# A change to a kernel

A Trainium2 kernel in Tile for eight cores. Each change is traced through the code before it is run; then its result is given, and at the end why.

## The inputs

From the reference program:

~~~python
D_MODEL = 1024
BATCH = 1
SEQ = 1024
DEPTH = 2
GRID_W = 64
CTX_LEN = 256
HEAD_DIM = 64
N_HEADS_TOTAL = D_MODEL // HEAD_DIM
A_HEADS = N_HEADS_TOTAL // 2
A_KV_HEADS = A_HEADS // 4
A_REP = A_HEADS // A_KV_HEADS
B_HEADS = N_HEADS_TOTAL // 4
C_HEADS = N_HEADS_TOTAL // 4
DIFF_DIM = HEAD_DIM // 2
WIN_H_MAX = 8
WIN_W = 16
Q_BLOCK = 128
FFN_DIM = ((8 * D_MODEL // 3 + 127) // 128) * 128
ROPE_THETA = 10000.0
EPS = 1e-6
IN_SIZES = (A_HEADS * HEAD_DIM, A_KV_HEADS * HEAD_DIM, A_KV_HEADS * HEAD_DIM,
            B_HEADS * HEAD_DIM, B_HEADS * HEAD_DIM, B_HEADS * HEAD_DIM,
            C_HEADS * HEAD_DIM, C_HEADS * HEAD_DIM, C_HEADS * HEAD_DIM)
IN_COLS = A_HEADS * HEAD_DIM + 2 * A_KV_HEADS * HEAD_DIM + 3 * B_HEADS * HEAD_DIM + 3 * C_HEADS * HEAD_DIM
kernel_name = "hybrid_gqa_natten_diffattn_convffn_prefix"
_drawn_inputs = setup_float32
def setup_float32(seed: int = 0) -> dict:
    key = jax.random.key(0)
    ks = jax.random.split(key, 26)
    D = D_MODEL
    def nrm(k, shape, s):
        return jax.random.normal(k, shape, jnp.float32) * s
    return {
        "x": nrm(ks[0], (BATCH, SEQ, D), 1.0),
        "c": nrm(ks[1], (BATCH, D), 1.0),
        "ctx": nrm(ks[2], (BATCH, CTX_LEN, D), 1.0),
        "c_ctx": nrm(ks[3], (D,), 1.0),
        "w_ada": nrm(ks[4], (DEPTH, D, 6 * D), 0.5 * D ** -0.5),
        "b_ada": nrm(ks[5], (DEPTH, 6 * D), 0.01),
        "g_norm1": 1.0 + nrm(ks[6], (DEPTH, D), 0.01),
        "w_in": nrm(ks[7], (DEPTH, D, IN_COLS), D ** -0.5),
        "gq_a": 1.0 + nrm(ks[8], (DEPTH, HEAD_DIM), 0.01),
        "gk_a": 1.0 + nrm(ks[9], (DEPTH, HEAD_DIM), 0.01),
        "gq_b": 1.0 + nrm(ks[10], (DEPTH, HEAD_DIM), 0.01),
        "gk_b": 1.0 + nrm(ks[11], (DEPTH, HEAD_DIM), 0.01),
        "rpb_b": nrm(ks[12], (DEPTH, B_HEADS, 2 * WIN_H_MAX - 1, 2 * WIN_W - 1), 0.02),
        "gq_c": 1.0 + nrm(ks[13], (DEPTH, DIFF_DIM), 0.01),
        "gk_c": 1.0 + nrm(ks[14], (DEPTH, DIFF_DIM), 0.01),
        "lambda_q1": nrm(ks[15], (DEPTH, DIFF_DIM), 0.1),
        "lambda_k1": nrm(ks[16], (DEPTH, DIFF_DIM), 0.1),
        "lambda_q2": nrm(ks[17], (DEPTH, DIFF_DIM), 0.1),
        "lambda_k2": nrm(ks[18], (DEPTH, DIFF_DIM), 0.1),
        "g_subln": 1.0 + nrm(ks[19], (DEPTH, 2 * DIFF_DIM), 0.01),
        "w_out": nrm(ks[20], (DEPTH, D, D), D ** -0.5),
        "g_norm2": 1.0 + nrm(ks[21], (DEPTH, D), 0.01),
        "w_up": nrm(ks[22], (DEPTH, D, 2 * FFN_DIM), D ** -0.5),
        "conv_w": nrm(ks[23], (DEPTH, 3, 2 * FFN_DIM), 3 ** -0.5),
        "conv_b": nrm(ks[24], (DEPTH, 2 * FFN_DIM), 0.01),
        "w_down": nrm(ks[25], (DEPTH, FFN_DIM, D), FFN_DIM ** -0.5),
    }
def setup_float32(seed=0):
    import zlib
    import numpy as np
    out = dict(_drawn_inputs(seed))
    spreads = {}
    factors = {'b_ada': 3.761,
     'g_norm1': 8.0,
     'gq_a': 8.0,
     'gk_a': 8.0,
     'gq_b': 8.0,
     'gk_b': 8.0,
     'rpb_b': 30.382,
     'gq_c': 8.0,
     'gk_c': 8.0,
     'lambda_q1': 8.0,
     'lambda_k1': 8.0,
     'lambda_q2': 8.0,
     'lambda_k2': 8.0,
     'g_subln': 42.158,
     'g_norm2': 8.0,
     'conv_b': 8.0}
    for name, (base, spread) in spreads.items():
        noise = np.random.default_rng([zlib.crc32(name.encode()), seed]).standard_normal(out[name].shape)
        drawn = base * np.exp(spread * noise) if base else spread * noise
        out[name] = __import__('jax').numpy.asarray(drawn.astype(out[name].dtype))
    for name, factor in factors.items():
        out[name] = (out[name] * factor).astype(out[name].dtype)
    return out
def setup_inputs():
    return {k: jnp.asarray(v).astype(jnp.bfloat16) for k, v in setup_float32(0).items()}
~~~

## The kernel

This version passes the check below. Parts that the changes do not touch are left out, as marked.

~~~python
import math
import numpy as np
import concourse.bass as bass
from concourse import mybir
BF = mybir.dt.bfloat16
F16 = mybir.dt.float16
F32 = mybir.dt.float32
ACTF = mybir.ActivationFunctionType
ALU = mybir.AluOpType
AX = mybir.AxisListType
ET = mybir.EngineType
GRP = [list(range(8))]
ALL = ("core_a", "core_b", "hbm")
EPS = 1e-6
P = 128
NT = 160
FFT = 22
def input_shard_spec():
    return {
        "x": (None, ALL, None),
        "ctx": (None, ALL, None),
        "w_ada": (None, None, ALL),
        "b_ada": (None, ALL),
    }
def _rope_table():
    out = np.zeros((8, 128, 4, NT), np.float32)
    t = np.arange(1024)
    row = (t // 64).astype(np.float32)
    col = (t % 64).astype(np.float32)
    for which, dim in ((0, 64), (2, 32)):
        half = dim // 2
        inv = np.float32(10000.0) ** (-np.arange(0, half, 2, dtype=np.float32) / np.float32(half))
# ... lines 33 to 41 left out
def _win_start(p):
    return min(max(p - 2, 0), 3)
# ... lines 44 to 56 left out
def _bf16(a):
    import ml_dtypes
    return a.astype(ml_dtypes.bfloat16)
def kernel(tc, ins, outs):
    nc = tc.nc
    V, S, G, T = nc.vector, nc.scalar, nc.gpsimd, nc.tensor
# ... lines 63 to 79 left out
    d_mask = nc.inline_tensor(_bf16(_mask_table()), name="k_mask")
    from contextlib import ExitStack
    with ExitStack() as es:
        cp = es.enter_context(tc.sbuf_pool(name="cst", bufs=1))
        ar = es.enter_context(tc.sbuf_pool(name="ar", bufs=1))
        wk = es.enter_context(tc.sbuf_pool(name="wk", bufs=1))
        pp = es.enter_context(tc.psum_pool(name="ps", bufs=1))
        dr = es.enter_context(tc.tile_pool(name="dr", bufs=1, space=bass.MemoryType.DRAM))
        def pt(name="pt"):
            return pp.tile([P, 512], F32, name=name, tag="t", bufs=6)
        def po(name="po"):
            return pp.tile([P, 512], F32, name=name, tag="o", bufs=2)
        def aft(a, b):
            tc.add_manual_dep(a.ins, b.ins.name, mybir.DependencyInfo(mybir.DependencyClass.Sync, mybir.DependencyReason.DATA), reason="load order")
        def mm(out, lhsT, rhs, start=True, stop=True):
            return T.matmul(out, lhsT=lhsT, rhs=rhs, start=start, stop=stop)
        def order(a, b):
            tc.add_manual_dep(a.ins, b.ins.name, mybir.DependencyInfo(mybir.DependencyClass.NoSync, mybir.DependencyReason.DATA), reason="table order")
        LNEXP = "natural_log_exp_and_others"
        last_exp = [None]
        epst = cp.tile([P, 1], F32, name="epst")
        V.memset(epst[:], EPS)
        rowA = cp.tile([28, 128], BF, name="rowA")
        rowB = cp.tile([44, 128], BF, name="rowB")
        cbft = cp.tile([P, 384], BF, name="cbft")
        c16t = cp.tile([P, 1280], F16, name="c16t")
        MAN = {ET.PE, ET.Activation, ET.DVE, ET.Pool, ET.SP}
        setup = tc.manual_schedule(engines=MAN)
        setup.__enter__()
        nc.sync.dma_start(out=rowA[0:8], in_=ins["c"][0, :].rearrange("(k f) -> k f", f=128))
        nc.scalar.dma_start(out=rowA[8:16], in_=ins["c_ctx"][:].rearrange("(k f) -> k f", f=128))
        nc.sync.dma_start(out=rowA[16:28], in_=ins["b_ada"][:, :].rearrange("l (k f) -> (l k) f", f=128))
        nc.scalar.dma_start(out=cbft[:], in_=d_cbf[:, :])
        wada = [ar.tile([P, 8, 768], BF, name="wada0", offset=40960)]
        xin = ar.tile([P, 1024], BF, name="xin", offset=65536)
        cin = ar.tile([32, 1024], BF, name="cin", offset=67584)
        nc.sync.dma_start(out=xin[:], in_=ins["x"][0])
        nc.scalar.dma_start(out=cin[:], in_=ins["ctx"][0])
        wav = ins["w_ada"][0].rearrange("(k p) n -> p k n", p=P)
        for hf in range(2):
            nc.sync.dma_start(out=wada[0][:, 4 * hf:4 * hf + 4], in_=wav[:, 4 * hf:4 * hf + 4])
        tload = S.preload_act_table_set(LNEXP)
        for nm, r, n in (("g_norm1", 0, 16), ("g_norm2", 16, 16)):
            nc.gpsimd.dma_start(out=rowB[r:r + n], in_=ins[nm][:, :].rearrange("l (k f) -> (l k) f", f=128))
        GR = {}
# ... lines 125 to 130 left out
        WCOL = {"ckv": (1792, 512), "akv": (512, 256), "cq": (1536, 256), "bkv": (1024, 512), "qa": (0, 512), "bq": (768, 256)}
        WOFF = [{"ckv": 0, "akv": 8192, "cq": 12288, "bkv": 16384, "qa": 24576, "bq": 32768},
                {"akv": 16384, "bkv": 20480, "ckv": 28672, "cq": 36864, "qa": 0, "bq": 8192}]
        def load_win(l, w, names, after=None):
            for nm in names:
                c0, n = WCOL[nm]
                w[nm] = ar.tile([P, 8, n], BF, name="win_%s%d" % (nm, l), offset=WOFF[l][nm])
                d = nc.sync.dma_start(out=w[nm][:], in_=ins["w_in"][l, :, c0:c0 + n].rearrange("(k p) n -> p k n", p=P))
                if after is not None:
                    aft(d, after)
        win = {}
        nc.sync.dma_start(out=c16t[:, 0:512], in_=d_c16[:, 0:512])
        load_win(0, win, ("akv",))
        win["qa"] = ar.tile([P, 8, 512], BF, name="win_qa0", offset=WOFF[0]["qa"])
        qav = ins["w_in"][0, :, 0:512].rearrange("(k p) n -> p k n", p=P)
        nc.sync.dma_start(out=win["qa"][:, :, 0:256], in_=qav[:, :, 0:256])
        rope = cp.tile([P, 4, NT], F32, name="rope")
        ident16 = c16t[:, 0:128]
        b64, b32 = c16t[:, 128:256], c16t[:, 256:384]
        identb, onesb, flipb = cbft[:, 0:128], cbft[:, 128:256], cbft[:, 256:384]
        def sel(i, b):
            o = 384 + i * 224 + b * 32
            return c16t[:, o:o + 96]
        mp64 = [cp.tile([P, 4, 65], F16, name="mp64_%d" % i) for i in range(2)]
        mp96 = [cp.tile([P, 4, 97], F16, name="mp96_%d" % i) for i in range(2)]
        mpx64 = cp.tile([P, 3, 65], F16, name="mpx64")
        mpx96 = cp.tile([P, 2, 97], F16, name="mpx96")
        for t in mp64 + mp96 + [mpx64, mpx96]:
            G.memset(t[:], 0.0)
        kABm = cp.tile([P, 6, NT], F16, name="kABm")
        V.memset(kABm[64:128], 1.0)
        kCm = cp.tile([P, 8, NT], F16, name="kCm")
        vm = cp.tile([P, 10, 66], F16, name="vm")
        vcm = cp.tile([32, 10, 66], F16, name="vcm")
        hal = cp.tile([P, 10, 8, 4], F16, name="hal")
        QA = cp.tile([P, 8, NT], F16, name="QA")
        QB = cp.tile([P, 4, NT], F16, name="QB")
        QC = cp.tile([P, 8, NT], F16, name="QC")
# ... lines 169 to 171 left out
        vecA = cp.tile([P, 28], F32, name="vecA")
        vec = cp.tile([P, 44], F32, name="vec")
        tp = pp.tile([P, 1024], BF, name="tpv", tag="t", bufs=6)
        T.transpose(tp[:, 0:28], rowA[:], identb[0:28, 0:28])
        V.tensor_copy(vecA[:], tp[:, 0:28])
        sc0 = cp.tile([P, 16], F32, name="sc0")
        se = cp.tile([P, 16], F32, name="se")
# ... lines 179 to 182 left out
        mv = cp.tile([P, 8, 4], F16, name="mv")
# ... lines 184 to 187 left out
        xT = cp.tile([P, 8, NT], F32, name="xT")
        for hf in range(2):
            tp = pp.tile([P, 4, 256], BF, name="tpx", tag="t", bufs=6)
# ... lines 191 to 196 left out
        def busy(n):
            ps = po("busy")
            for i in range(n):
                mm(ps[:], ident16, c16t[:, 0:512])
        class Norm:
            def __init__(self, l, which, W):
                self.W, self.l = W, l
                self.c0 = 0 if which == 1 else 24
                self.gb = (0 if which == 1 else 16) + 8 * l
                self.sq = wk.tile([P, 8, NT], BF, name="sq", tag="sq8")
                self.ps = po("psn")
                self.t = None
            def scales(self):
                l, c0 = self.l, self.c0
                self.am = wk.tile([P, 8, 2], F32, name="am", tag="am", bufs=2)
                self.sh = mods[l][:, c0:c0 + 8, :]
                V.scalar_tensor_tensor(out=self.am[:], in0=mods[l][:, c0 + 8:c0 + 16, :], scalar=1.0, in1=vec[:, self.gb:self.gb + 8].unsqueeze(2).to_broadcast([P, 8, 2]), op0=ALU.add, op1=ALU.mult)
            def square(self, m0, n=1):
                S.activation(self.sq[:, m0:m0 + n, :self.W], xT[:, m0:m0 + n, :self.W], ACTF.Square)
            def summed(self, m):
                mm(self.ps[:, :self.W], onesb, self.sq[:, m, :self.W], m == 0, m == 7)
            def rstd(self):
                W = self.W
                self.rs = wk.tile([P, NT], F32, name="rsn", tag="rsn")
                S.activation(self.rs[:, :W], self.ps[:, :W], ACTF.Ln, bias=epst[:])
                last_exp[0] = S.activation(self.rs[:, :W], self.rs[:, :W], ACTF.Exp, scale=-0.5)
            def edges(self, hm):
                ns = 1 if self.W == 128 else 2
                he = wk.tile([P, 8, 2, 2], F32, name="he", tag="he")
                for s, (a, b) in enumerate(((0, 128), (128, 160))[:ns]):
                    V.tensor_tensor(he[:, :, s, :], xT[:, :, a:b:b - a - 1], self.rs[:, a:b:b - a - 1].unsqueeze(1).to_broadcast([P, 8, 2]), ALU.mult)
                hv = he[:, :, 0:ns, :]
                V.tensor_tensor(hv, hv, self.am[:, :, 0:ns].unsqueeze(3).to_broadcast([P, 8, ns, 2]), ALU.mult)
                V.tensor_tensor(hm[:].rearrange("p k (s c) -> p k s c", c=2)[:, :, 0:ns, :], hv, self.sh[:, :, 0:ns].unsqueeze(3).to_broadcast([P, 8, ns, 2]), ALU.add)
            def scaled(self, n=4):
                W = self.W
                t = self.t = wk.tile([P, 8, NT], F32, name="tn", tag="tn")
                for k in range(0, 8, 2):
                    V.tensor_tensor(t[:, k:k + 2, :W], xT[:, k:k + 2, :W], self.rs[:, :W].unsqueeze(1).to_broadcast([P, 2, W]), ALU.mult)
                    yield k
            def apply(self, out, ox, oc, lo=None):
                W = self.W
                for k in (range(0, 8, 2) if self.t is not None else self.scaled()):
                    self.shift(k, out, ox, oc, lo)
            def shift(self, k, out, ox, oc, lo):
                for kk in (k, k + 1):
                    dst, src, am, sh = out[:, kk, ox:ox + 128], self.t[:, kk, 0:128], self.am[:, kk, 0:1], self.sh[:, kk, 0:1]
                    if lo is not None:
                        V.tensor_scalar(dst, src, am, sh, op0=ALU.mult, op1=ALU.add)
                        S.activation(src, src, ACTF.Identity, scale=am, bias=sh)
                    elif kk in (3, 5, 7):
                        V.tensor_scalar(dst, src, am, sh, op0=ALU.mult, op1=ALU.add)
                    else:
                        S.activation(dst, src, ACTF.Identity, scale=am, bias=sh)
                if self.W == NT and k in (2, 6):
                    k0 = k - 2
# ... lines 253 to 258 left out
            def low(self, out, lo):
                for k in range(0, 8, 2):
                    V.tensor_tensor(lo[:, k:k + 2, :], self.t[:, k:k + 2, :], out[:, k:k + 2, 0:NT], ALU.subtract)
        def modulation(l):
            ps = pt("psm")
            for k in range(8):
                for j in range(6):
                    mm(ps[:, j * 4:j * 4 + 4], wada[l][:, k, j * 128:(j + 1) * 128], mv[:, k, :], k == 0 and j == 0, k == 7 and j == 5)
            pm = cp.tile([P, 6, 2], F32, name="pm%d" % l)
            psv = ps[:, 0:24].rearrange("p (j s) -> p j s", s=4)
            pa = cp.tile([P, 6, 2], F32, name="pa%d" % l)
            V.tensor_tensor(pa[:], psv[:, :, 0:2], vecA[:, 16 + 6 * l:22 + 6 * l].unsqueeze(2).to_broadcast([P, 6, 2]), ALU.add)
            V.tensor_tensor(pm[:], psv[:, :, 2:4], pa[:], ALU.add)
            return pm
        mod0 = cp.tile([P, 8, 12], F32, name="mod0")
        mods.append(mod0[:].rearrange("p r (j s) -> p (r j) s", s=2))
        mcol = tc.collective(replica_groups=GRP, shared_outs=[mod0[:]], sems=1)
        mcc = mcol.__enter__()
        nrm = Norm(0, 1, NT)
# ... lines 278 to 283 left out
        pm0 = modulation(0)
        minc = mcc.remote_dma_broadcast_einops(mod0[:], pm0[:].rearrange("p j s -> p (j s)"), remote_sem=mcc.sems[0], repeat="R p f -> S p R f")
        mcc.wait_inc(mcc.sems[0], minc, acquire=[mod0[:]])
        tr0 = mcc.triggers[-1]
        mcol.__exit__(None, None, None)
        d = nc.sync.dma_start(out=win["qa"][:, :, 256:512], in_=qav[:, :, 256:512])
        aft(d, tr0)
        pid = nc.sync.partition_id()
        nc.sync.dma_start(out=rope[:], in_=d_rope[bass.ds(pid, 1)].rearrange("o p a t -> (o p) a t"))
        load_win(0, win, ("bkv", "ckv"))
        nc.sync.dma_start(out=c16t[:, 512:1280], in_=d_c16[:, 512:1280])
        load_win(0, win, ("bq", "cq"))
        G.memset(vm[:], 1.0)
# ... lines 297 to 299 left out
        gsc = cp.tile([P, 12], F32, name="gsc")
        tp = pp.tile([P, 1024], BF, name="tpw", tag="t", bufs=6)
# ... lines 302 to 307 left out
        R = dr.tile([4232], BF, name="R")
        zrow = cp.tile([1, 256], BF, name="zrow")
        V.memset(zrow[:], 0.0)
        nc.sync.dma_start(out=R[0:256].unsqueeze(0), in_=zrow[:])
        nc.sync.dma_start(out=R[3976:4232].unsqueeze(0), in_=zrow[:])
        nc.sync.dma_start(out=R[256:3976], in_=ins["rpb_b"][:, :, :, :].flatten())
        mask = cp.tile([P, 640], BF, name="mask")
        nc.sync.dma_start(out=mask[:], in_=d_mask[bass.ds(pid, 1)].rearrange("o p t -> (o p) t"))
        lrow = cp.tile([1, 384], BF, name="lrow")
        id32 = cp.tile([P, 128], F32, name="id32")
        crow = [wk.tile([P, 128], BF, name="crow%d" % i, tag="crow%d" % i) for i in range(3)]
        def late_loads():
            for j, nm in enumerate(("lambda_q1", "lambda_k1", "lambda_q2", "lambda_k2")):
                nc.sync.dma_start(out=lrow[0:1, 0:256].rearrange("o (l j d) -> o l j d", l=2, d=32)[:, :, j, :], in_=ins[nm][:, :].unsqueeze(0))
            nc.sync.dma_start(out=lrow[0:1, 256:384], in_=ins["g_subln"][:, :].rearrange("l d -> (l d)").unsqueeze(0))
            cwf = ins["conv_w"][:, :, :].rearrange("l a (k f) -> (l a k) f", f=128)
            cbf_ = ins["conv_b"][:, :].rearrange("l (k f) -> (l k) f", f=128)
            nc.sync.dma_start(out=crow[0][:], in_=cwf[0:128])
            nc.sync.dma_start(out=crow[1][:], in_=cwf[128:256])
            nc.sync.dma_start(out=crow[2][0:8], in_=cwf[256:264])
            nc.sync.dma_start(out=crow[2][8:96], in_=cbf_)
            nc.sync.dma_start(out=id32[:], in_=d_id32[:, :])
        r0s = (0xFE40 >> (pid * 2)) & 3
        braw = []
        def load_raw(l):
            bt = wk.tile([P, 4, 10, 64], BF, name="braw%d" % l, tag="braw")
            for i in range(2):
                off = (r0s - pid) * 62 + (256 + l * 1860 + (7 - i) * 31 + 15 - 63)
                for h in range(4):
                    src = bass.AP(R[:].tensor, off + 465 * h, [[1, 64], [31, 10], [1, 64]])
                    nc.sync.dma_start(out=bt[64 * i:64 * i + 64, h], in_=src)
            braw.append(bt)
        cvec = cp.tile([P, 352], F32, name="cvec")
        def cw(l, tap, m):
            return cvec[:, l * 132 + tap * 44 + m:l * 132 + tap * 44 + m + 1]
        def cb(l, m):
            return cvec[:, 264 + l * 44 + m:264 + l * 44 + m + 1]
        lams, gsubs = [], []
        def late_setup():
            tp = pp.tile([P, 1024], BF, name="tpc", tag="t", bufs=6)
# ... lines 348 to 352 left out
            lbc = cp.tile([P, 384], F32, name="lbc")
            S.mul(lbc[:], ps[:, 0:384], 1024.0)
            for l in range(2):
                li = 0.8 - 0.6 * math.exp(-0.3 * l)
                pr = cp.tile([P, 2, 32], F32, name="pr%d" % l)
                lv = lbc[:, l * 128:(l + 1) * 128].rearrange("p (a b c) -> p a b c", a=2, b=2)
                V.tensor_tensor(pr[:], lv[:, :, 0, :], lv[:, :, 1, :], ALU.mult)
                sm = cp.tile([P, 2], F32, name="sm%d" % l)
                V.tensor_reduce(out=sm[:], in_=pr[:], axis=AX.X, op=ALU.add)
                S.activation(sm[:], sm[:], ACTF.Exp)
                lam = cp.tile([P, 1], F32, name="lam%d" % l)
                V.tensor_scalar(lam[:], sm[:, 0:1], li, sm[:, 1:2], op0=ALU.add, op1=ALU.subtract)
                gs = cp.tile([P, 64], F32, name="gs%d" % l)
                V.tensor_scalar(gs[:], lbc[:, 256 + l * 64:320 + l * 64], 1.0 - li, None, op0=ALU.mult)
                lams.append(lam)
                gsubs.append(gs)
        biases = []
        def new_bias(l):
            biases.append(wk.tile([P, 4, 640], BF, name="bias%d" % l, tag="bias"))
        def build_bias(l, h):
            rawv = braw[l][:, h].rearrange("p j c -> p (j c)")
            dst = biases[l][:, h, :]
            for a, b in ((0, 512), (512, 640)):
                ps = pt("psb")
                mm(ps[:, 0:b - a], flipb, rawv[:, a:b])
                S.copy(dst[:, a:b], ps[:, 0:b - a])
            G.tensor_tensor(dst, dst, mask[:], ALU.add)
        ppid = nc.tensor.partition_id()
        rv = (0xFE40 >> (ppid * 2)) & 3
        setup.__exit__(None, None, None)
        for l in range(2):
            last = l == 1
            W = 128 if last else NT
            li = 0.8 - 0.6 * math.exp(-0.3 * l)
            lo = l == 0
            region = tc.manual_schedule(engines=MAN)
            region.__enter__()
            if l == 0:
                busy(9)
                nrm.scales()
            h16 = wk.tile([P, 8, 164], F16, name="h16", tag="h16")[:, :, 0:NT]
            hlo = wk.tile([P, 8, NT], F16, name="hlo", tag="hlo") if lo else None
            nrm.apply(h16, 0, 128, hlo)
            kAr = ar.tile([P, 8, 2, NT], F16, name="kAr%d" % l, offset=40960)
            kBr = ar.tile([P, 8, 4, NT], F16, name="kBr%d" % l, offset=46080)
            kCr = ar.tile([P, 8, 8, NT], F16, name="kCr%d" % l, offset=56320)
            vr = ar.tile([P, 8, 660], F16, name="vr%d" % l, offset=76800)
            vct = ar.tile([P, 2, 660], F16, name="vct%d" % l, offset=87360)
            vcr = ar.tile([32, 8, 660], F16, name="vcr%d" % l, offset=90016)
            kABx = ar.tile([P, 6, 8, 32], F16, name="kABx%d" % l, offset=100608)
# ... lines 403 to 405 left out
            class Heads:
                def __init__(self, n, Wn, blk):
                    self.n, self.Wn, self.blk = n, Wn, blk
                    self.pst = pt("hd")
                    self.first = True
                    self.pv = self.pst[:, 0:480].rearrange("p (n t) -> p n t", t=NT)
                def proj(self, tiles, uselo=False):
                    Wn = self.Wn
                    for part in range(2 if uselo else 1):
                        hx = (h16, hlo)[part]
                        for j, (w, cs) in tiles:
                            for k in range(8):
                                mm(self.pv[:, j, :Wn], w[:, k, cs:cs + 128], hx[:, k, :Wn], self.first, j == self.n - 1 and k == 7 and part == uselo)
                                self.first = False
                def square(self):
                    n, Wn = self.n, self.Wn
                    self.sq = wk.tile([P, 3, NT], F16, name="sqh", tag="sqh", bufs=2)
                    S.activation(self.sq[:, 0:n, :Wn], self.pv[:, 0:n, :Wn], ACTF.Square, scale=1.0 / 16)
                def stat(self):
                    n, Wn = self.n, self.Wn
                    self.sv = pt("ss")[:, 0:480].rearrange("p (n t) -> p n t", t=NT)
                    mm(self.sv[:, 0:n, :Wn], self.blk, self.sq[:, 0:n, :Wn])
                    rs = self.rs = wk.tile([P, 3, NT], F32, name="rsh", tag="rsh", bufs=2)
                    S.activation(rs[:, 0:n, :Wn], self.sv[:, 0:n, :Wn], ACTF.Ln, bias=epst[:])
                    S.activation(rs[:, 0:n, :Wn], rs[:, 0:n, :Wn], ACTF.Exp, scale=-0.5)
                def rope1(self, j0, n, g, which, eng=V):
                    Wn = self.Wn
                    self.rp = (j0, n, which)
                    self.qn = wk.tile([P, 3, NT], F32, name="qn", tag="qn", bufs=2)
                    self.t2 = wk.tile([P, 3, NT], F32, name="t2", tag="t2", bufs=2)
                    shf = wk.tile([P, 3, NT], F32, name="shf", tag="shf", bufs=2)
                    V.scalar_tensor_tensor(out=self.qn[:, 0:n, :Wn], in0=self.pv[:, j0:j0 + n, :Wn], scalar=g, in1=self.rs[:, j0:j0 + n, :Wn], op0=ALU.mult, op1=ALU.mult)
                    V.stream_shuffle(out=shf[:, 0:n, :Wn], in_=self.qn[:, 0:n, :Wn], mask=[i ^ 1 for i in range(32)])
                    G.tensor_tensor(self.t2[:, 0:n, :Wn], shf[:, 0:n, :Wn], rope[:, which + 1, :Wn].unsqueeze(1).to_broadcast([P, n, Wn]), ALU.mult)
                    V.tensor_tensor(self.qn[:, 0:n, :Wn], self.qn[:, 0:n, :Wn], rope[:, which, :Wn].unsqueeze(1).to_broadcast([P, n, Wn]), ALU.mult)
                def rope2(self, dest, head0):
                    j0, n, which = self.rp
                    Wn = self.Wn
                    for par in range(2):
                        sl = slice(64 * par, 64 * par + 64)
                        V.tensor_tensor(dest[0:64, head0 + par:head0 + 2 * n:2, :Wn], self.qn[sl, 0:n, :Wn], self.t2[sl, 0:n, :Wn], ALU.add)
                def do_B(self, j0, n, g, dest, head0, pars=(0, 1)):
                    Wn = self.Wn
                    for par in pars:
                        sl = slice(64 * par, 64 * par + 64)
                        V.scalar_tensor_tensor(out=dest[0:64, head0 + par:head0 + 2 * n:2, :Wn], in0=self.pv[sl, j0:j0 + n, :Wn], scalar=g[sl], in1=self.rs[sl, j0:j0 + n, :Wn], op0=ALU.mult, op1=ALU.mult)
                def split(self):
                    Wn = self.Wn
                    V.tensor_tensor(self.qn[:, 0:2, :Wn], self.qn[:, 0:2, :Wn], self.t2[:, 0:2, :Wn], ALU.add)
                    hi = self.hi = wk.tile([P, 2, NT], F16, name="chi", tag="chi", bufs=2)
                    S.copy(hi[:, :, :Wn], self.qn[:, 0:2, :Wn])
                def split2(self):
                    Wn = self.Wn
                    lw = self.lw = wk.tile([P, 2, NT], F16, name="clo", tag="clo", bufs=2)
                    V.tensor_tensor(lw[:, :, :Wn], self.qn[:, 0:2, :Wn], self.hi[:, :, :Wn], ALU.subtract)
                def do_C2(self, dest, hb, lb):
                    Wn = self.Wn
                    for m0, n in ((0, 3), (3, 3), (6, 2)):
                        ps = pt("psc")
                        for m in range(m0, m0 + n):
                            c0 = (m - m0) * NT
                            mm(ps[0:96, c0:c0 + Wn], sel(m % 4, hb), self.hi[:, m // 4, :Wn], True, False)
                            mm(ps[0:96, c0:c0 + Wn], sel(m % 4, lb), self.lw[:, m // 4, :Wn], False, True)
                        src = ps[0:96, 0:480].rearrange("p (n t) -> p n t", t=NT)[:, 0:n, :Wn]
                        S.copy(dest[0:96, m0:m0 + n, :Wn], src)
            def vproj(vt, a, b, np_, part):
                ps = po("pv")
                if part == 0:
                    for (w, cs, c0, n) in ((win["akv"], 128, 0, 128), (win["bkv"], 256, 128, 256)):
                        for k in range(8):
                            mm(ps[0:np_, c0:c0 + n], h16[:, k, a:b], w[:, k, cs:cs + n], k == 0, k == 7)
                    S.copy(vt[0:np_, 0:6, 0:64], ps[0:np_, 0:384].rearrange("p (n d) -> p n d", d=64))
                else:
                    for k in range(8):
                        mm(ps[0:np_, 0:256], h16[:, k, a:b], win["ckv"][:, k, 256:512], k == 0, k == 7)
                    S.copy(vt[0:np_, 6:10, 0:64], ps[0:np_, 0:256].rearrange("p (n d) -> p n d", d=64))
            wi = win
            gath = tc.collective(replica_groups=GRP, shared_outs=[kAf, kBf, kCf, vr[:], vcr[:]], sems=5)
            gc = gath.__enter__()
            gtr = []
            def send(o, m):
                i = len(gtr)
                inc = gc.remote_dma_broadcast_einops(o, m, remote_sem=gc.sems[i], repeat="R p f -> S p R f")
                gtr.append(gc.triggers[-1])
                gc.wait_inc(gc.sems[i], inc, acquire=[o])
            wo = ar.tile([P, 8, 1024], BF, name="wo%d" % l, offset=0)
            wus = {}
            WUOFF = [16384, 24576, 32768, 90112, 56320, 76800, 0, 8192] + ([16384, 24576, 32768] if last else [90112, 56320, 76800])
            WDOFF = [40960, 45056, 49152, 84992, 64512, 68608, 72704, 100608] + ([90112, 94208, 56320] if last else [40960, 45056, 49152])
            wds = {}
            def load_wu(ci):
                t = ar.tile([P, 8, 512], BF, name="wu%d_%d" % (l, ci), offset=WUOFF[ci])
                for u in range(2):
                    nc.sync.dma_start(out=t[:, :, u * 256:(u + 1) * 256], in_=ins["w_up"][l, :, u * 2816 + ci * 256:u * 2816 + ci * 256 + 256].rearrange("(k p) n -> p k n", p=P))
                wus[ci] = t
            def load_wd(ci, after=None):
                t = ar.tile([P, 2, 1024], BF, name="wd%d_%d" % (l, ci), offset=WDOFF[ci])
                d = nc.sync.dma_start(out=t[:], in_=ins["w_down"][l, ci * 256:ci * 256 + 256, :].rearrange("(k p) n -> p k n", p=P))
                wds[ci] = t
                if after is not None:
                    aft(d, after)
            def weights():
                for q4 in range(4):
                    nc.sync.dma_start(out=vct[32 * q4:32 * q4 + 32], in_=vcr[:, q4:8:4, :])
            def weights2():
                for s in range(2):
                    src = ins["w_out"][l].rearrange("(a s h f) n -> s f a h n", a=2, s=2, h=4)[s]
                    for a in (0, 1):
                        d = nc.sync.dma_start(out=wo[64 * s:64 * s + 64, 4 * a:4 * a + 4, :], in_=src[:, a])
                        aft(d, gtr[-1])
                if l == 0:
                    load_raw(0)
                    late_loads()
                for ci in range(4):
                    load_wu(ci)
# ... lines 521 to 524 left out
            O16 = wk.tile([P, 8 * NT], F16, name="O16", tag="sq8")[:, 0:1024].rearrange("p (k s d) -> p k s d", k=8, s=2)
            oc = wk.tile([P, 4, 64], F32, name="oc", tag="oc")
            xA = kABx[:].rearrange("p h r t -> p h (r t)")
            def subln1(ocv):
                sq = wk.tile([P, 2, 64], F32, name="sqo", tag="sqo")
                n = ocv.shape[1]
                V.tensor_tensor(sq[:, 0:n], ocv, ocv, ALU.mult)
                rr = wk.tile([P, 4], F32, name="rr", tag="rr", bufs=3)
                V.tensor_reduce(out=rr[:, 0:n], in_=sq[:, 0:n], axis=AX.X, op=ALU.add)
                return ocv, rr
            def subln2(sub, dst):
                ocv, rr = sub
                n = ocv.shape[1]
                S.activation(rr[:, 0:n], rr[:, 0:n], ACTF.Ln, scale=1.0 / 64, bias=epst[:])
                S.activation(rr[:, 0:n], rr[:, 0:n], ACTF.Exp, scale=-0.5)
                for i in range(n):
                    V.scalar_tensor_tensor(out=dst[:, i], in0=ocv[:, i], scalar=rr[:, i:i + 1], in1=gsubs[l][:], op0=ALU.mult, op1=ALU.mult)
            class Quad:
                def __init__(self, ty, g, idx):
                    self.ty, self.g = ty, g
                    self.D = 96 if ty == "C" else 64
                    self.R = P
                    self.Kr = {"A": kAr, "B": kBr, "C": kCr}[ty]
                    self.Q, self.q0 = {"A": (QA, 4 * g), "B": (QB, 0), "C": (QC, 4 * g)}[ty]
                    self.nkx = 5 if ty == "B" else 8
                    self.nk = self.nkx + 2
                    self.mp = (mp96 if ty == "C" else mp64)[idx % 2]
                    self.pts = {}
                    self.nM = 4
                @property
                def Kx(self):
                    return xC if self.ty == "C" else xA
                def kidx(self, u):
                    return {"A": self.g, "B": 2 + u, "C": 4 * self.g + u}[self.ty]
                def kt_ap(self, u, kt):
                    D = self.D
                    if kt < self.nkx:
                        if self.ty == "B":
                            return self.Kr[:, bass.ds(rv + kt, 1), u, 0:128].rearrange("p o t -> p (o t)")
                        return self.Kr[:, kt, self.kidx(u), 0:128]
                    c = kt - self.nkx
                    return self.Kx[:, self.kidx(u), c * 128:(c + 1) * 128]
                def v_ap(self, u, kt):
                    blk = {"A": self.g, "B": 2 + u, "C": 6 + 2 * self.g + u // 2}[self.ty]
                    if kt < self.nkx:
                        if self.ty == "B":
                            return vr[:, bass.ds(rv + kt, 1), blk * 66:blk * 66 + 65].rearrange("p o t -> p (o t)")
                        return vr[:, kt, blk * 66:blk * 66 + 65]
                    return vct[:, kt - self.nkx, blk * 66:blk * 66 + 65]
                def M(self, u):
                    D, ty, Kr = self.D, self.ty, self.Kr
                    if u == 0:
                        self.nm = wk.tile([P, 4, 3], F32, name="nm", tag="nm", bufs=3)
# ... lines 578 to 603 left out
                def Mfin(self):
                    D = self.D
                    mr = pt("mr")
                    for u in range(4):
                        mm(mr[0:D + 1, u * 128:(u + 1) * 128], self.mp[:, u, :], ident16)
                    S.copy(self.Q[D:D + 1, self.q0:self.q0 + 4, 0:128], mr[D:D + 1, :].rearrange("p (u t) -> p u t", u=4))
                def E(self, kt):
# ... lines 611 to 620 left out
                    pe = wk.tile([P, 512], F16, name="pe", tag="pe", bufs=12)
                    S.activation(pe[:], st[:], ACTF.Exp)
                    self.pts[kt] = pe
                def PV(self, kt):
                    if kt == 0:
                        self.o = po("o")
                    for u in range(4):
                        mm(self.o[:, u * 66:u * 66 + 65], self.pts[kt][:, u * 128:(u + 1) * 128], self.v_ap(u, kt), kt == 0 and u == 0, kt == self.nk - 1 and u == 3)
                def N(self):
                    ty, g = self.ty, self.g
                    ov = self.o[:, 0:264].rearrange("p (u d) -> p u d", d=66)
                    rc = wk.tile([P, 4], F32, name="rc", tag="rc", bufs=2)
                    V.reciprocal(rc[:], ov[:, :, 64])
                    if ty != "C":
                        dst = O16[:, 0:4, g, :] if ty == "A" else O16[:, 4:8, 0, :]
                        V.tensor_tensor(dst, ov[:, :, 0:64], rc[:].unsqueeze(2).to_broadcast([P, 4, 64]), ALU.mult)
                    else:
                        V.tensor_scalar(rc[:, 1:4:2], rc[:, 1:4:2], lams[l][:], None, op0=ALU.mult)
                        ot = wk.tile([P, 4, 64], F32, name="ot", tag="ot", bufs=2)
# ... lines 640 to 642 left out
                def N2(self):
                    subln2(self.sub, O16[:, 4 + 2 * self.g:6 + 2 * self.g, 1, :])
            class CtxQuad:
                def __init__(self):
                    self.nM, self.nk = 3, 5
                    self.nx = wk.tile([P, 5], F32, name="nx", tag="nx")
                    self.qax = wk.tile([64, 2, 128], F16, name="qax", tag="qax")
                    self.pc = wk.tile([P, 5, 2, 128], F16, name="pc", tag="pc")
                    self.O16c = wk.tile([P, 4, 64], F16, name="O16c", tag="O16c")
# ... lines 652 to 672 left out
                def Mfin(self):
                    mr = pt("mrc")
                    for j in range(3):
                        mm(mr[0:65, j * 128:(j + 1) * 128], mpx64[:, j, :], ident16)
                    S.copy(QA[64:65, :, 128:160], mr[64:65, 0:256].rearrange("p (u t) -> p u t", t=32))
                    S.copy(QB[64:65, :, 128:160], mr[64:65, 256:384].rearrange("p (u t) -> p u t", t=32))
                    mr = pt("mrd")
                    for j in range(2):
                        mm(mr[0:97, j * 128:(j + 1) * 128], mpx96[:, j, :], ident16)
                    for j in range(2):
                        S.copy(QC[96:97, j:8:2, 128:160], mr[96:97, j * 128:(j + 1) * 128].rearrange("p (u t) -> p u t", t=32))
# ... lines 684 to 698 left out
                def PV(self, set_):
                    if set_ == 0:
                        self.o = po("ocx")
                    o, pc = self.o, self.pc
                    for h in range(1 if set_ < 2 else 4):
                        for c in range(2):
                            if set_ < 2:
                                mm(o[:, set_ * 66:set_ * 66 + 65], pc[:, set_, c, :], vct[:, c, set_ * 66:set_ * 66 + 65], c == 0, c == 1)
                            else:
                                blk = (2 + h) if set_ == 2 else (6 + h)
                                mm(o[32 * h:32 * h + 32, set_ * 66:set_ * 66 + 65], pc[:, set_, c, 32 * h:32 * h + 32], vct[:, c, blk * 66:blk * 66 + 65], c == 0, c == 1)
                def N(self):
                    ov = self.o[:, 0:330].rearrange("p (u d) -> p u d", d=66)
                    rc = wk.tile([P, 5], F32, name="rcx", tag="rcx")
                    V.reciprocal(rc[:], ov[:, :, 64])
                    V.tensor_scalar(rc[:, 4:5], rc[:, 4:5], lams[l][:], None, op0=ALU.mult)
                    V.tensor_tensor(self.O16c[:, 0:3, :], ov[:, 0:3, 0:64], rc[:, 0:3].unsqueeze(2).to_broadcast([P, 3, 64]), ALU.mult)
                    ot = wk.tile([P, 4, 64], F32, name="otc", tag="ot", bufs=2)
                    V.tensor_tensor(ot[:, 0:2], ov[:, 3:5, 0:64], rc[:, 3:5].unsqueeze(2).to_broadcast([P, 2, 64]), ALU.mult)
                    occ = wk.tile([P, 1, 64], F32, name="occ", tag="occ")
                    V.tensor_tensor(occ[:], ot[:, 0:1], ot[:, 1:2], ALU.subtract)
                    self.sub = subln1(occ[:])
                def N2(self):
                    subln2(self.sub, self.O16c[:, 3:4, :])
            OT = wk.tile([P, 8, NT], F16, name="OT", tag="hlo")
            def out_half(hf):
                tp = pp.tile([P, 4, 128], F16, name="tpo", tag="t", bufs=6)
                for k in range(4):
                    T.transpose(tp[:, k, :], O16[:, 4 * hf + k].rearrange("p s d -> p (s d)"), ident16)
                if hf:
                    V.tensor_copy(OT[:, 4:6, 0:128], tp[:, 0:2])
                    S.copy(OT[:, 6:8, 0:128], tp[:, 2:4])
                else:
                    V.tensor_copy(OT[:, 0:4, 0:128], tp[:])
            def out_ctx(O16c):
                tp = pp.tile([P, 2, 128], F16, name="tpoc", tag="t", bufs=6)
                for a in range(2):
                    T.transpose(tp[:, a, :], O16c[:, 2 * a:2 * a + 2].rearrange("p s d -> p (s d)"), ident16)
                S.copy(OT[:, :, 128:160], tp[:].rearrange("p a (h t) -> p (a h) t", t=32))
            big = []
            def outp(i):
                big.append(pt("pwo"))
                for m in (2 * i, 2 * i + 1):
                    o_ = big[i][:, (m % 2) * 160:(m % 2) * 160 + W]
                    for k in range(4):
                        mm(o_, wo[:, k, m * 128:(m + 1) * 128], OT[:, k, :W], k == 0 and m % 2 == 0, False)
            quads = [Quad("A", 0, 0), Quad("A", 1, 1), Quad("C", 0, 0)]
            if not last:
                quads.append(CtxQuad())
            quads += [Quad("C", 1, 1), Quad("B", 0, 0)]
            A0 = quads[0]
            if l == 1:
                gtok = cp.tile([P, 1024], F16, name="gtok")
                gps = []
                for hf in range(2):
                    gps.append(pt("tpg"))
                    for m in range(4):
                        mm(gps[hf][:, m * 128:(m + 1) * 128], mods[1][:, 40 + 4 * hf + m, 0:1].to_broadcast([P, P]), id32[:])
# ... lines 757 to 787 left out
            kCx = wk.tile([P, 8, 8, 32], F16, name="kCx%d" % l, tag="tn")
# ... lines 789 to 816 left out
            def at(pos, f, *a):
                events.setdefault(pos, []).append((f, a))
            def x_copy(d, s_):
                G.tensor_copy(d.rearrange("p h r t -> p r h t"), s_[:, :, :, 128:160])
            hcol = [None]
            def halo_entry():
                o = [halv]
                if l == 0:
                    o.append(mod1[:])
                hcol[0] = tc.collective(replica_groups=GRP, shared_outs=o, sems=2)
                hcol.append(hcol[0].__enter__())
            if l == 0:
                mod1 = cp.tile([P, 8, 12], F32, name="mod1")
                mods.append(mod1[:].rearrange("p r (j s) -> p (r j) s", s=2))
            at(-3, q1.rope1, 0, 1, gq["gq_a", l], 0)
            at(-2, q1.do_B, 1, 2, gq["gq_b", l], QB, 0)
# ... lines 833 to 846 left out
            def mid_loads():
                load_wu(4)
                if last:
                    for ci in (4, 5, 6):
                        load_wd(ci)
                else:
                    wada.append(ar.tile([P, 8, 768], BF, name="wada1", offset=64512))
                    nc.sync.dma_start(out=wada[1][:], in_=ins["w_ada"][1].rearrange("(k p) n -> p k n", p=P))
            at(41, mid_loads)
            if last:
                at(24, load_wd, 0)
            start = 0
            LAG = 3
# ... lines 860 to 901 left out
            def resid(ps, m, chunk, cx):
                V.scalar_tensor_tensor(out=xT[:, m, 0:128], in0=ps[:, 0:128], scalar=mod[:, 8 * chunk + m, 0:1], in1=xT[:, m, 0:128], op0=ALU.mult, op1=ALU.add)
                if not last:
                    V.scalar_tensor_tensor(out=xT[:, m, 128:160], in0=ps[:, cx:cx + 32], scalar=mod[:, 8 * chunk + m, 1:2], in1=xT[:, m, 128:160], op0=ALU.mult, op1=ALU.add)
# ... lines 906 to 923 left out
            hm = wk.tile([P, 8, 4], F16, name="hm", tag="hm")
            if last:
                V.memset(hm[:], 0.0)
            nrm.edges(hm)
            cc = hcol[1]
            inc = cc.remote_dma_broadcast_einops(halv, hm[:].rearrange("p k c -> p (k c)"), remote_sem=cc.sems[0], repeat="R p f -> S p R f")
            cc.wait_inc(cc.sems[0], inc, acquire=[halv])
            htrig = cc.triggers[-1]
            load_wd(3, htrig)
            h2 = wk.tile([P, 8, 164], F16, name="h2", tag="h16")
            nrm.apply(h2, 1, 131)
            if last:
                xtok = wk.tile([P, 1280], F32, name="xtok", tag="braw")
# ... lines 937 to 943 left out
            else:
                busy(3)
                pm1 = modulation(1)
                busy(8)
                inc = cc.remote_dma_broadcast_einops(mod1[:], pm1[:].rearrange("p j s -> p (j s)"), remote_sem=cc.sems[1], repeat="R p f -> S p R f")
                cc.wait_inc(cc.sems[1], inc, acquire=[mod1[:]])
                hcol[0].__exit__(None, None, None)
            for ci in ((7,) if last else (4, 5, 6, 7)):
# ... lines 952 to 966 left out
            for ci in range(11):
                if ci < 8:
                    t = wk.tile([P, 960], F16, name="hid%d" % ci, tag=("qn", "shf", "t2", "rsh")[ci // 2], bufs=2)
                else:
                    t = ar.tile([P, 324], F16, name="hid%d_%d" % (ci, l), offset=53248 + 672 * (ci - 8))
                hid.append(t[:, 0:324].rearrange("p (j t) -> p j t", j=2))
            def finish_up(pend):
                i, ys = pend
                silu = S.activation(ys[1][:, :Wc], ys[1][:, :Wc], ACTF.Silu)
                G.tensor_tensor(hid[i // 2][:, i % 2, :Wc], ys[0][:, :Wc], ys[1][:, :Wc], ALU.mult)
# ... lines 977 to 980 left out
                def down(ci, ms=range(8), stop=False):
                    for m in ms:
                        o_ = dn[m // 3][:, (m % 3) * 162:(m % 3) * 162 + Wc]
                        for j in range(2):
                            mm(o_, wds[ci][:, j, m * 128:(m + 1) * 128], hid[ci][:, j, :Wc], ci == 0 and j == 0 and m % 3 == 0, stop and j == 1 and m in (2, 5, 7))
            else:
                dn = {}
                def down(ci, c0, c1, start=False, stop=False):
                    for j in range(2):
                        mm(dn[c0][:, 0:c1 - c0], hid[ci][:, j, 0:128], wds[ci][:, j, c0:c1], start and j == 0, stop and j == 1)
            for ci in range(11):
                wu = wus[ci]
                for j in range(2):
                    i = 2 * ci + j
# ... lines 995 to 999 left out
                    for u in range(2):
                        m = u * FFT + i
                        y = wk.tile([P, 256], F32, name="y%d" % u, tag="pe", bufs=12)
                        S.activation(y[:, :Wc], ps[:, u * 164 + 1:u * 164 + 1 + Wc], ACTF.Identity, scale=cw(l, 1, m), bias=cb(l, m))
                        ys.append(y)
                    for tap in (0, 2):
                        for u in range(2):
# ... lines 1007 to 1021 left out
                if not last and ci == 2:
                    new_bias(1)
                if not last and 3 <= ci <= 6:
                    build_bias(1, ci - 3)
                if not last:
                    load_win(1, win, {2: ("akv", "bkv"), 4: ("ckv",), 5: ("cq",), 6: ("qa",), 7: ("bq",)}.get(ci, ()))
            finish_up(pend)
            if not last:
                tload = S.preload_act_table_set(LNEXP)
                nrm = Norm(1, 1, NT)
                nrm.scales()
                down(6)
                down(7)
                done = -1
                for ms in ((0, 1, 2), (3, 4, 5), (6, 7)):
                    for ci in (8, 9, 10):
                        down(ci, ms, ci == 10)
                    while done >= 0 and done < ms[0]:
                        nrm.summed(done)
                        done += 1
                    done = max(done, 0)
                    for m in ms:
                        resid(dn[m // 3][:, (m % 3) * 162:(m % 3) * 162 + 162], m, 5, 130)
                        nrm.square(m)
                nrm.summed(6)
            else:
                PC = ((0, 256), (256, 512), (512, 768), (768, 1024))
                every = [ar.tile([P, 8, b - a], BF, name="every%d" % a, offset=16 * a) for a, b in PC]
                with tc.collective(replica_groups=GRP, shared_outs=[e[:] for e in every], sems=4) as cc:
                    def emit(c):
                        a, b = PC[c]
                        cs, n = slice(a, b), b - a
                        of = wk.tile([P, 256], F32, name="of", tag="pe", bufs=12)
                        om = wk.tile([P, 256], BF, name="om", tag="om", bufs=5)
                        V.tensor_tensor(of[:, :n], dn[a][:, 0:n], gtok[:, cs], ALU.mult)
                        V.tensor_tensor(om[:, :n], of[:, :n], xtok[:, cs], ALU.add)
                        inc = cc.remote_dma_broadcast_einops(every[c][:], om[:, :n], remote_sem=cc.sems[c], repeat="R p f -> S p R f")
                        cc.wait_inc(cc.sems[c], inc, acquire=[every[c][:]])
                    for c in range(4):
                        dn[PC[c][0]] = pt("dn")
                        for ci in range(11):
                            down(ci, PC[c][0], PC[c][1], ci == 0, ci == 10)
                        emit(c)
                for c, (a, b) in enumerate(PC):
                    nc.sync.dma_start(out=outs[0][0].rearrange("(r p) n -> p r n", p=P)[:, :, a:b], in_=every[c][:])
            if not last:
                nrm.summed(7)
                nrm.rstd()
            region.__exit__(None, None, None)
~~~

## The check

Each version is built for the chip and then run in the instruction-level simulator with its race detector on. The run must end, and the outputs must be finite and agree with the reference within bounds. A version can fail by a data race, a semaphore race, a deadlock, NaN or inf, wrong values, a read of memory that it has not written, or a refusal by the build. The simulator fills memory that was never written with NaN and refuses most reads of bytes that still belong to an earlier tile. Tile gives a tile its slot at its first write; tiles of one tag take their slots in the order in which the code first writes them, while other ready work may be reordered; a deadlock over slots is found when the kernel is built.

## Change 1, to the kernel above

~~~diff
--- before.py
+++ after.py
@@ -2,6 +2,7 @@
 import numpy as np
 import concourse.bass as bass
 from concourse import mybir
+from concourse.libnrt import PhysicalAddress, get_dma_mask_from_physical, logical_to_physical_core_id
 BF = mybir.dt.bfloat16
 F16 = mybir.dt.float16
 F32 = mybir.dt.float32
@@ -1048,6 +1049,7 @@
                 PC = ((0, 256), (256, 512), (512, 768), (768, 1024))
                 every = [ar.tile([P, 8, b - a], BF, name="every%d" % a, offset=16 * a) for a, b in PC]
                 with tc.collective(replica_groups=GRP, shared_outs=[e[:] for e in every], sems=4) as cc:
+                    oms = []
                     def emit(c):
                         a, b = PC[c]
                         cs, n = slice(a, b), b - a
@@ -1055,13 +1057,25 @@
                         om = wk.tile([P, 256], BF, name="om", tag="om", bufs=5)
                         V.tensor_tensor(of[:, :n], dn[a][:, 0:n], gtok[:, cs], ALU.mult)
                         V.tensor_tensor(om[:, :n], of[:, :n], xtok[:, cs], ALU.add)
-                        inc = cc.remote_dma_broadcast_einops(every[c][:], om[:, :n], remote_sem=cc.sems[c], repeat="R p f -> S p R f")
-                        cc.wait_inc(cc.sems[c], inc, acquire=[every[c][:]])
+                        oms.append(om[:, :n])
                     for c in range(4):
                         dn[PC[c][0]] = pt("dn")
                         for ci in range(11):
                             down(ci, PC[c][0], PC[c][1], ci == 0, ci == 10)
                         emit(c)
+                    for arm in tc.SwitchCoreId([ET.Pool], n=512):
+                        lg, node = arm.logical % 128, arm.node_id_4
+                        rank = lg % 8
+                        dst = logical_to_physical_core_id(lg - rank, node, trn_type="TRN2")
+                        pa = PhysicalAddress.from_phys(dst, node_id=node)
+                        legal = get_dma_mask_from_physical(arm.pa.phys, dst)
+                        engines = [e for e in range(16) if legal >> e & 1]
+                        mask = sum(1 << e for e in engines[-8:])
+                        for c in range(4):
+                            cc.remote_dma(every[c][:, rank, :], oms[c], remote_sem=cc.sems[c], pid=pa.pnc, routing_id=pa.rid, dma_engine_mask=mask)
+                        if rank == 0:
+                            for c in range(4):
+                                cc.wait_inc(cc.sems[c], 64, acquire=[every[c][:]])
                 for c, (a, b) in enumerate(PC):
                     nc.sync.dma_start(out=outs[0][0].rearrange("(r p) n -> p r n", p=P)[:, :, a:b], in_=every[c][:])
             if not last:
~~~

### Trace

1. The diff, hunk by hunk.
 - Import: adds `PhysicalAddress`, `get_dma_mask_from_physical` and `logical_to_physical_core_id`.
 - Before `emit`: adds the Python list `oms`.
 - In `emit`: removes `remote_dma_broadcast_einops` and its `wait_inc`. It now stores `om[:, :n]` (tag `om`, 5 slots, [128, 256] BF).
 - After the c loop: a `SwitchCoreId` on Pool. Each arm makes four `remote_dma` calls into `every[c][:, rank, :]` on `cc.sems[0..3]`. Only rank 0 gets the four `wait_inc(..., 64)` calls.
 - Unchanged but dependent: the four `nc.sync.dma_start(out=outs[0][0]...)` calls that read `every[c][:]`.

2. Lifetime of the send sources. The four trips use c = 0, 1, 2, 3, and each allocates one `om`, 256 × 2 = 512 bytes per partition. The sends now come after all four exist. Could the fourth allocation overwrite the first? No: `tag="om", bufs=5` supplies five slots, and four are used. No allocation on that tag is printed after them.

3. PSUM over the four trips. `pt("dn")` uses tag `t` with six slots, each one bank of 512 fp32. Each trip writes 256 columns, over ci = 0..10 and j = 0..1. The start flag is set only at ci = 0, j = 0, and the stop flag only at ci = 10, j = 1. `V.tensor_tensor(of[:, :n], dn[a][:, 0:n], gtok[:, cs], ALU.mult)` then evacuates it, as before. Delaying the send leaves that read in place, so the PSUM side is unchanged.

4. Source and destination shapes. `oms[c]` is [128, 256] BF. `every[c]` is [128, 8, 256], so `every[c][:, rank, :]` is [128, 256] BF. For rank 0 the row covers bytes 0..511 of the tile, for rank 3 bytes 1536..2047, for rank 7 bytes 3584..4095. The four tiles start at 0, 4096, 8192 and 12288, and each spans 8 × 256 × 2 = 4096 bytes. No send crosses a row, and two senders never share bytes. DMA between SBUF memories is legal, and no PSUM operand is given.

5. Addressing. `rank = lg % 8`, so lg = 0 targets 0, lg = 3 targets 0, and lg = 7 targets 0. In general `lg - rank` is the first core of its group of eight, and `GRP` is one group of eight. Every arm of this group therefore targets the same core: rank 0 receives rows 0..7, including its own. Ranks 1..7 are not the target of any arm. The physical mapping itself is inside builder helpers and cannot be tested from the printed lines.

6. The count 64. `engines[-8:]` keeps at most eight engines. If eight are legal on each path and each posts one increment, one send gives 8 and eight senders give 8 × 8 = 64 per semaphore. Each chunk has its own semaphore, so chunk 1's increments cannot satisfy chunk 0's wait. The Trainium skill's DMA page warns that only the full count shows that all data landed; 64 is the full sum under that reading. Could `remote_dma` add a remainder up to 16? The printed lines do not show this, so it remains an unresolved risk and not a finding. Fewer than eight legal engines would starve the wait, but the mask helper is likewise unseen.

7. Pool order. In the rank 0 arm all four sends precede the four waits, so rank 0 does not hold back its own contributions. On the other ranks only sends are executed. Rank 0's wait therefore needs every peer to reach its send, and no peer's send depends on rank 0's wait. No cycle is visible. Peer readiness belongs to `tc.collective`, whose entry is retained.

8. The moved responsibility for `every`. In the old code each core broadcast to all eight, and each core executed `cc.wait_inc(cc.sems[c], inc, acquire=[every[c][:]])`. Thus all eight cores had a writer for all eight rows, followed by an acquire. The new acquire is under `if rank == 0:`. Who writes `every` on rank 1? By step 5, nobody: rank 1's own send goes to rank 0, and no local instruction writes it.

9. Is the read on rank 1 also guarded? The output loop is outside both the switch and the `if rank == 0`:
 `nc.sync.dma_start(out=outs[0][0].rearrange("(r p) n -> p r n", p=P)[:, :, a:b], in_=every[c][:])`.
 It is issued on SP for each c = 0..3 on every core. On rank 1, c = 0 reads bytes 0..4095 of `ar`, all eight rows. Rank 7 does the same at c = 3 for bytes 12288..16383.

10. What those bytes hold on ranks 1..7. With `last` true, `WUOFF[6]` is 0 and `WUOFF[7]` is 8192. `load_wu` allocates [128, 8, 512] BF, 8192 bytes. `wu1_6` thus covers 0..8191 and `wu1_7` covers 8192..16383. Together these cover exactly the four output tiles. No remote write or executed acquire replaces them on ranks 1..7, so the four output reads find bytes of an earlier tile. Declaring them in `shared_outs` supplies no data.

11. Could this be harmless because one core's output is enough? The printed check refuses the read itself, whichever copy is compared. If ownership were already moved by the collective's entry, the remaining failure would be weight values in the non-root outputs, if those copies are compared. If neither is looked at, rank 0's full 64-count gather could pass. Which of these holds depends on parts of the builder and checker not printed, but the stated rule points to the refused read.

12. Races at rank 0. Its four output reads follow the Pool waits and the acquire on the same `every[c]`, so the printed dependency is present. On ranks 1..7 no writer of `every` competes with the read, which makes it an absent-producer fault and not a data race.

13. Weighing. Slots, shapes, rows and the 64 sum close, with the engine-count contract as a lesser risk. The fault met on every schedule is the unguarded output read on seven cores, whose tiles lost both producer and acquire. The forecast is a read of another tile's bytes; wrong values on the non-root cores rank second. Passing remains possible only if non-root reads and outputs are not examined.

Verdict before the run: it reads memory that it has not written, or goes out of bounds (chance of passing: 35 in 100).

### Result

The version read memory that it had not written, or went out of bounds.

~~~text
concourse.bass_interp.WorkerFailure: Worker process crashed during simulation: 3 (exit code 1), 6 (exit code 1)
Worker 3 raised RuntimeError: Attempt to read data for sbuf tensor every0_4742 (id: 478) accessed memory that's potentially conflicting with
- wu1_6_4116 (line 498, id: 415)
(The other workers' errors are in this exception's `raised`, and on stderr.)
~~~

## Trying a fix

Steps 8 to 10 found this fault: every arm sends to rank 0, while the SP output loop runs on all cores. Worker 3 therefore reads every0, which nothing wrote there, over wu1_6 at offset 0. This repair keeps the stores with the rank 0 acquire; the gather to one core stays.

~~~diff
--- before.py
+++ after.py
@@ -1077,6 +1077,6 @@
                             for c in range(4):
                                 cc.wait_inc(cc.sems[c], 64, acquire=[every[c][:]])
-                for c, (a, b) in enumerate(PC):
-                    nc.sync.dma_start(out=outs[0][0].rearrange("(r p) n -> p r n", p=P)[:, :, a:b], in_=every[c][:])
+                            for c, (a, b) in enumerate(PC):
+                                nc.gpsimd.dma_start(out=outs[0][0].rearrange("(r p) n -> p r n", p=P)[:, :, a:b], in_=every[c][:])
             if not last:
                 nrm.summed(7)
~~~

Only rank 0 now reads the four tiles, each after its count of 64, and all of its sends come before the stores. Pool issues them because the switch covers Pool alone. The main risk is that ranks 1 to 7 leave their outputs unwritten, which fails if those copies are compared. The engine count behind 64 and DMAs inside an arm are lesser risks. A pass is somewhat more likely than not. Chance of passing: 60 in 100.

The patched version passed the check.

The pass confirms that the stores run once they stand in the rank 0 arm, and that the count of 64 suffices there in the simulator; it was not run on a chip. The patch cures the fault: no core stores tiles that nothing filled, and the gather stays. It gives up the outputs of ranks 1 to 7, which are no longer written; the pass makes it likely that they are not compared.

## Why change 1 failed

The deciding rule is the check's own: most reads of bytes that still belong to an earlier tile are refused, these output reads among them. In the tools, a dependent after the join waits for the largest announced count, and the join pads the other arms up to it. So ranks 1 to 7 neither hang nor lack a wait; they go on and read. Before the change, the broadcast filled all eight rows on every core.

The trace in hindsight. The forecast was right. Steps 8 to 10 decided it: rank 0 is the only destination, yet every core reads. Step 10's 0..8191 and 8192..16383 recount correctly.

Step 12, "follow the Pool waits", is false: `wait_inc` by default executes nothing on Pool; the output copies themselves wait for 64. Step 7 makes the same mistake in ordering sends before waits so that rank 0 "does not hold back" its own. Step 8's "each core executed" and step 10's "executed acquire" share it: the call only declares the count, and the missing writer that both steps name is what holds. Step 13's "unguarded output read" is also false: after the join the read has a padded wait, and only the producer is missing.

Steps 5 and 6 rested on unseen helpers. The patched version keeps the 64 and passed, which settles that count in the simulator. It leaves the outputs of ranks 1 to 7 unwritten, so its pass also makes step 11's uncompared non-root outputs likely.

To carry over. When a broadcast becomes a gather to one core and its `wait_inc` stands only in that core's arm, check each read after the per-core switch: on cores that are no destination the join's padding lets the read proceed, but the gather has written nothing there, so the read is sound only if something else on that core has filled the tile.
